# A change to a kernel

A Trainium2 kernel in raw Bass. Each change is traced through the code before it is run; then its result is given, and at the end why.

## The inputs

From the reference program:

~~~python
D_MODEL = 1024
BATCH = 1
SEQ = 256
DEPTH = 2
ATTN_HEADS = 8
HEAD_DIM = 64
ATTN_WIDTH = ATTN_HEADS * HEAD_DIM
CONV_WIDTH = D_MODEL - ATTN_WIDTH
CONV_K = 3
ROPE_DIM = HEAD_DIM // 4
ROPE_THETA = 500000.0
DILATED_PAIRS = ((128, 1), (512, 4), (2048, 16))
SSM_GROUP = 16
SSM_GROUPS = D_MODEL // SSM_GROUP
SSM_STATE = 64
D_FF = ((8 * D_MODEL // 3 + 255) // 256) * 256
N_EXPERTS = 8
TOP_K = 2
D_FF_EXPERT = 7 * D_MODEL // 2
RMS_EPS = 1e-6
N_EVEN = (DEPTH + 1) // 2
N_ODD = DEPTH // 2
EVEN_SPLITS = (ATTN_WIDTH, 2 * ATTN_WIDTH, 3 * ATTN_WIDTH,
               3 * ATTN_WIDTH + CONV_WIDTH, 3 * ATTN_WIDTH + 2 * CONV_WIDTH)
kernel_name = 'hybrid_dilated_conv_s5_moe_trunk'
~~~

The reference program's inputs, by name, type and shape:

~~~text
x: float32 [1, 256, 1024]
c: float32 [1, 1024]
positions: int32 [1, 256]
mod_w: float32 [2, 1024, 6144]
mod_b: float32 [2, 6144]
norm_mix_g: float32 [2, 1024]
norm_ffn_g: float32 [2, 1024]
ev_w_in: float32 [1, 1024, 3072]
ev_conv_w: float32 [1, 3, 512]
ev_w_out: float32 [1, 1024, 1024]
ffn_w_gate: float32 [1, 1024, 2816]
ffn_w_up: float32 [1, 1024, 2816]
ffn_w_down: float32 [1, 2816, 1024]
ssm_a_re: float32 [1, 64, 64]
ssm_a_im: float32 [1, 64, 64]
ssm_log_step: float32 [1, 64]
ssm_b_re: float32 [1, 64, 64, 16]
ssm_b_im: float32 [1, 64, 64, 16]
ssm_c_re: float32 [1, 64, 16, 64]
ssm_c_im: float32 [1, 64, 16, 64]
ssm_d: float32 [1, 1024]
glu_w: float32 [1, 1024, 2048]
glu_b: float32 [1, 2048]
moe_router_w: float32 [1, 1024, 8]
moe_router_b: float32 [1, 8]
moe_w_gate: float32 [1, 8, 1024, 3584]
moe_w_up: float32 [1, 8, 1024, 3584]
moe_w_down: float32 [1, 8, 3584, 1024]
final_norm_g: float32 [1024]
~~~

## The kernel

This version passes the check below. Parts that the changes do not touch are left out, as marked.

~~~python
from contextlib import ExitStack
import numpy as np
import concourse.bass as bass
from concourse import mybir
ALU = mybir.AluOpType
ACT = mybir.ActivationFunctionType
AX = mybir.AxisListType
F32 = mybir.dt.float32
I32 = mybir.dt.int32
P = 128
D = 1024
T = 256
NC = D // P
EPS = 1e-6
HEADS, HEAD = 8, 64
D_FF = 2816
D_FFE = 3584
EXPERTS = 8
FB = 256
FF_UNITS = D_FF // FB
ROUND = 512
ROUNDS = D_FFE // ROUND
BLK = 32
LEAST = 2
SLOT = 128
UPTO = [min(8 * (e + 1), 14 + 2 * e) if e else 8 for e in range(EXPERTS)]
MOST = UPTO[-1]
GATHERS = MOST * BLK // SLOT
GATHERED = [-(-n * BLK // SLOT) for n in UPTO]
GATHER_AT = [range(GATHERED[e - 1] if e else 0, GATHERED[e]) for e in range(EXPERTS)]
GU, DN = 2, 1
STEP = GU + DN
PAIRS = ROUNDS * EXPERTS * STEP
assert T <= 8 * BLK and MOST == 2 * T // BLK + LEAST * (EXPERTS - 2)
GROUPS, GCH, STATES = 64, 16, 64
LB = P // GCH
KB = T // LB
TILES = GROUPS * STATES // P
BATCHES = 4
BT = TILES // BATCHES
RING = 14
PIECE = 2048
W_IN, W_OUT, SSM, GLU = 12, 4, 3 * BATCHES, 8
MORE, MORE_AT = 2, EXPERTS * STEP
MOD_GROUPS = 24
GAP_MODS, ROUTER_MODS = range(19, 22), range(22, MOD_GROUPS)
DENSE = 2 * GAP_MODS.stop + W_IN + W_OUT + 3 * FF_UNITS
PRE = DENSE + SSM + GLU + 2 * len(ROUTER_MODS)
C_ID, C_ROT, C_ONE, C_TRI, C_BIAS, C_IOTA, C_REV, C_INV = 0, 240, 368, 496, 624, 1008, 1136, 1152
C_EPS, C_QUAD = 1153, 1154
C_THR, C_E1, C_E32, C_SID = 1155, 1161, 1169, 1185
C_SEL = 1213
C_ALL = 1341
K_C, K_MODB, K_GAIN, K_CONV, K_D, K_GLUB, K_ARE, K_AIM, K_LS, K_RB, K_RW = 0, 8, 104, 144, 156, 164, 180, 212, 244, 276, 292
K_ALL = 356
MAGIC = 12582912.0
PI_LOW = 3.1415925
def two_pi_parts():
    full = 2 * np.pi
    first = 6.28125
    second = float(np.float32(np.round((full - first) * 2 ** 20) / 2 ** 20))
    return first, second, float(np.float32(full - first - second))
def side_plan():
    uses = {("param", 0): 2, ("param", 1): 2, ("param", 2): 1, ("param", 3): 2, ("param", 4): 2}
    at = {}
    for q in range(BATCHES):
        for s in range(5):
            at.setdefault(5 + 7 * q + s, []).append(("param", q, s))
    segments = [n for n in range(3 * FF_UNITS + 1) if n != 2]
    free = [n for n in segments if n not in at and n < 3 * FF_UNITS]
    for g, n in zip(range(MOD_GROUPS // 2, GAP_MODS.start), free):
        at.setdefault(n, []).append(("rows", g, 0))
    plan, use = {}, 0
# ... lines 74 to 78 left out
PLAN = side_plan()
USE = {(kind, i, s): use for steps in PLAN.values() for kind, i, s, use in steps}
LATE_AT = {n: i for n, steps in PLAN.items() for kind, i, _, _ in steps if kind == "rows"}
assert list(LATE_AT.values()) == list(range(MOD_GROUPS // 2, GAP_MODS.start))
SIDE_USES = sum(2 if kind == "param" and i != 2 else 1 for steps in PLAN.values() for kind, _, i, _ in steps)
ROW_USES = [use for (kind, _, _), use in USE.items() if kind == "rows"]
def psum_count(use):
    return use + 1 - sum(u < use for u in ROW_USES)
def stream_order():
    def mod(a, b):
        return [("mod", i) for i in range(2 * a, 2 * b)]
    order = mod(0, 4) + [("in", w) for w in range(W_IN)] + mod(4, 10) + [("out", w) for w in range(W_OUT)] + mod(10, 12)
    def side(n):
        return [p for kind, g, _, _ in PLAN.get(n, []) if kind == "rows" for p in mod(g, g + 1)]
    for f in range(FF_UNITS):
        order += [("gate", f)] + side(3 * f) + [("up", f)] + side(3 * f + 1)
        if f:
            order += [("down", f - 1)] + side(3 * f + 2)
    return order + [("down", FF_UNITS - 1)] + mod(GAP_MODS.start, GAP_MODS.stop)
# ... lines 98 to 111 left out
PAIR_PLAN = pair_plan()
ORDER = stream_order()
AT = {key: n for n, key in enumerate(ORDER)}
assert len(ORDER) == DENSE
def trunk_kernel(nc, xt_in, pos_in, cols_in, consts_in, ssm_in, dense_in, expert_in, ssm_scr, out):
    ctx = ExitStack()
    with ctx:
        def sb(name, cols, dt=F32):
            return ctx.enter_context(nc.sbuf_tensor(name, [P, cols], dt))
        def sem(name):
            return ctx.enter_context(nc.semaphore(name))
        PS = ctx.enter_context(nc.psum_tensor("PS", [P, 8, 512], F32))
# ... lines 124 to 129 left out
        more = arena[:, MOST * 256:MOST * 256 + MORE * 2 * PIECE]
        extra = arena[:, MOST * 256 + MORE * 2 * PIECE:MOST * 256 + MORE * 2 * PIECE + 1612]
        acc = arena[:, MOST * 256 + MORE * 2 * PIECE + 1612:]
        ssm_par, bb, pows, phasor = acc[:, 0:2048], acc[:, 2048:3072], acc[:, 3072:4096], acc[:, 4096:6144]
        consts = sb("consts", C_ALL)
        cols = sb("cols", K_ALL)
        modc = sb("modc", 96)
        acol = sb("acol", 4 * NC)
        stat = sb("stat", T)
        items = sb("items", EXPERTS, I32)
        m8 = sb("m8", TILES)
        def chunked(b):
            return b.rearrange("p (c t) -> p c t", c=NC)
        A, B, H = chunked(buf_a), chunked(buf_b[:, :]), chunked(buf_h)
        def resid(k):
            return A if k < 2 else B
        def scratch(k):
            return B if k < 2 else A
        ident = consts[:, C_ID:C_ID + P]
        rot = consts[:, C_ROT:C_ROT + P]
        ones = consts[:, C_ONE:C_ONE + P]
        tri = consts[:, C_TRI:C_TRI + P]
        att_bias = consts[:, C_BIAS:C_BIAS + 384]
        iota = consts[:, C_IOTA:C_IOTA + P]
        rev = consts[:, C_REV:C_REV + 16]
        def swap16(rows, a, b):
            at = C_SEL + 32 * (2 * a + b)
            return consts[rows, at:at + 32]
        o = 0
        def take(n):
            nonlocal o
            o += n
            assert o <= 10240
            return work[:, o - n:o]
# ... lines 164 to 175 left out
        f_act, f_hid = take(512), take(1024)
        cz, kc = take(512), stat[:, :]
        o = 0
        ust, vbuf, zbuf, xz = take(2048), take(2048), take(2048), take(4096)
# ... lines 180 to 187 left out
        def take(n):
            nonlocal o
            o += n
            assert o <= 1612
            return extra[:, o - n:o]
        hbuf, hidT, reps = take(256), take(SLOT), take(1024)
        e_act_b, e_hid_b = stat[:, 0:SLOT], stat[:, SLOT:2 * SLOT]
        gtmp, accb, gtb = consts[:, 0:256], consts[:, 496:752], consts[:, 752:1008]
        r = [take(16) for _ in range(7)]
        r2 = [take(2) for _ in range(8)]
        over, nbs = take(48), [take(8) for _ in range(3)]
        slot_of = [take(2) for _ in range(2)]
        mod_bT = cols[:, K_MODB:K_MODB + 96]
        def gain(k):
            return cols[:, K_GAIN + 8 * k:K_GAIN + 8 * k + 8]
        def part(k, which):
            at = 48 * (k // 2) + 24 * (k % 2) + 8 * which
            return modc[:, at:at + 8]
        ssm = [ssm_par[:, i * 512:(i + 1) * 512].rearrange("p (t c) -> p t c", c=GCH) for i in range(4)]
        b_re, b_im, c_re, c_im = ssm
        cond_late, mod_turned = ssm_par[:, 0:NC * 32], ssm_par[:, NC * 32:NC * 32 + P]
        def row_late(n):
            at = NC * 32 + P * (1 + n % 4)
            return ssm_par[:, at:at + P]
        bb_re, bb_im = [bb[:, i * 512:(i + 1) * 512].rearrange("p (t c) -> p t c", c=GCH) for i in range(2)]
        rp_re, rp_im, fp_re, fp_im = [pows[:, i * 256:(i + 1) * 256].rearrange("p (t b) -> p t b", b=LB)
                                      for i in range(4)]
        ph_re, ph_im = [phasor[:, i * 1024:(i + 1) * 1024].rearrange("p (t k) -> p t k", k=KB) for i in range(2)]
        ring_full = [sem(f"ring_full{s}") for s in range(RING)]
        late_turned, cond_moved = sem("late_turned"), sem("cond_moved")
        piece_done = sem("piece_done")
        (cols_loaded, x_loaded, tables_loaded, ssm_loaded, dve_step, pos_loaded,) = [sem(n) for n in "cols_loaded x_loaded tables_loaded ssm_loaded dve_step pos_loaded".split()]
        (act_step, pool_step, cond_exp, cond_ready, dt_ready,) = [sem(n) for n in "act_step pool_step cond_exp cond_ready dt_ready".split()]
        (decay_arg, mag_ready, angle_ready, sines_ready, powers_ready,) = [sem(n) for n in "decay_arg mag_ready angle_ready sines_ready powers_ready".split()]
        (reversed_ready, squares_ready, sumsq_ready, rms_ready, norm_ready, h_ready,) = [sem(n) for n in "reversed_ready squares_ready sumsq_ready rms_ready norm_ready h_ready".split()]
        (x_updated, mod_taken, proj_act, proj_dve, rope_psum,) = [sem(n) for n in "x_updated mod_taken proj_act proj_dve rope_psum".split()]
        (rope_ready, u_padded, scores_ready, masked_ready, negmax_ready,) = [sem(n) for n in "rope_ready u_padded scores_ready masked_ready negmax_ready".split()]
        (exp_ready, probs_ready, pt_psum, pt_ready, pv_ready,) = [sem(n) for n in "exp_ready probs_ready pt_psum pt_ready pv_ready".split()]
        (attn_out, conv_out, gate_act, hid_ready, bsm_ready,) = [sem(n) for n in "attn_out conv_out gate_act hid_ready bsm_ready".split()]
        (ct_ready, cz_ready, param_psum, param_evac, bt_spilled,) = [sem(n) for n in "ct_ready cz_ready param_psum param_evac bt_spilled".split()]
        (ct_spilled, t_spilled, u_turned, u_ready, v_ready,) = [sem(n) for n in "ct_spilled t_spilled u_turned u_ready v_ready".split()]
        (xs_ready, xz_zeroed) = [sem(n) for n in "xs_ready xz_zeroed".split()]
        (y_laid, yd_ready, gelu_ready, sig_ready,) = [sem(n) for n in "y_laid yd_ready gelu_ready sig_ready".split()]
        (logits_ready, htm_psum, htm_ready, picked_ready, gap_ready,) = [sem(n) for n in "logits_ready htm_psum htm_ready picked_ready gap_ready".split()]
        (pick_exp, pos_ready, items_ready, places_ready, sel_ready,) = [sem(n) for n in "pick_exp pos_ready items_ready places_ready sel_ready".split()]
        (e_gather, hg_ready, spread_ready, spread_psum, reps_ready, more_full0, more_full1) = [sem(n) for n in "e_gather hg_ready spread_ready spread_psum reps_ready more_full0 more_full1".split()]
        (hbuf_ready, gu_done, silu_ready, e_hid, hidT_ready,) = [sem(n) for n in "hbuf_ready gu_done silu_ready e_hid hidT_ready".split()]
        (down_done, acc_done, part_zeroed, gate_part, gt_ready,) = [sem(n) for n in "down_done acc_done part_zeroed gate_part gt_ready".split()]
        (e_scat, e_x, final_ready,) = [sem(n) for n in "e_scat e_x final_ready".split()]
        (out_stored,) = [sem(n) for n in "out_stored".split()]
        def slot(n):
            return ring[:, (n % RING) * PIECE:(n % RING + 1) * PIECE]
        def expert_at(rnd, e):
            return (rnd * EXPERTS + e) * STEP
        def pair_slot(n):
            s = PAIR_PLAN[n][0]
            if s < RING // 2:
                return ring[:, 2 * s * PIECE:(2 * s + 2) * PIECE]
            s -= RING // 2
            return more[:, 2 * s * PIECE:(2 * s + 2) * PIECE]
        def pair_sem(n):
            s = PAIR_PLAN[n][0]
            return ring_full[2 * s] if s < RING // 2 else (more_full0, more_full1)[s - RING // 2]
        def pair_full(n):
            s = PAIR_PLAN[n][0]
            dense_uses = sum(m % RING == 2 * s for m in range(PRE)) if s < RING // 2 else 0
            return pair_sem(n), 16 * (dense_uses + sum(PAIR_PLAN[m][0] == s for m in range(n + 1)))
        def mod_cell(g):
            return PS[:, 6 + g // 4 % 2, g % 4 * P:(g % 4 + 1) * P]
        def gap_cell(n):
            return PS[:, 3, n * P:(n + 1) * P]
        def blocks_upto(eng):
            return [eng.value_load(items[0:1, e:e + 1], min_val=LEAST * (e + 1), max_val=UPTO[e]) for e in range(EXPERTS)]
        block = ctx.enter_context(nc.Block())
        @block.sync
        def _(sp):
            def load(n, src):
                if n >= RING:
                    sp.wait_ge(piece_done, n - RING + 1)
                sp.dma_start(slot(n), src).then_inc(ring_full[n % RING], 16)
            for n in range(DENSE):
                load(n, dense_in[n])
            sp.wait_ge(bt_spilled, 16 * BATCHES)
            sp.wait_ge(ct_spilled, 16 * BATCHES)
            sp.wait_ge(t_spilled, 16 * BATCHES)
            for n in range(SSM):
                load(DENSE + n, ssm_scr[n])
            for n in range(GLU):
                load(DENSE + SSM + n, dense_in[DENSE + n])
            for n in range(2 * len(ROUTER_MODS)):
                load(DENSE + SSM + GLU + n, dense_in[DENSE + GLU + n])
            def load_pair(n):
                sp.dma_start(pair_slot(n), expert_in[n]).then_inc(pair_sem(n), 16)
            for n in range(RING // 2):
                sp.wait_ge(piece_done, 1 + max(m for m in range(PRE) if m % RING in (2 * n, 2 * n + 1)))
                load_pair(n)
            sp.wait_ge(items_ready, 1)
            upto = blocks_upto(sp)
            for n in range(RING // 2, PAIRS):
                prior = PAIR_PLAN[n][1]
                if prior is None:
                    sp.wait_ge(e_gather, GATHERS)
                    sp.wait_ge(spread_psum, 1)
                else:
                    step, k = divmod(prior, STEP)
                    rnd, e = divmod(step, EXPERTS)
                    sp.wait_ge(gu_done if k < GU else down_done, upto[e] + upto[-1] * rnd)
                load_pair(n)
        AT_BT, AT_T, AT_CT = DENSE, DENSE + BATCHES, DENSE + 2 * BATCHES
        AT_GLU = DENSE + SSM
        @block.tensor
        def _(pe):
            used = [0]
            def piece():
                n = used[0]
                pe.wait_ge(ring_full[n % RING], 16 * (n // RING + 1))
                used[0] += 1
                return slot(n)
            def k_chunks(w):
                return w.rearrange("p (c n) -> p c n", c=NC)
            def sums(k, bank):
                for cp in range(4):
                    pe.wait_ge(squares_ready, 4 * k + cp + 1)
                    for c in (2 * cp, 2 * cp + 1):
                        mm = pe.matmul(PS[:, bank, 0:T], ones, scratch(k)[:, c, :], start=(c == 0), stop=(c == NC - 1))
                mm.then_inc(sumsq_ready, 1)
            def mod_rows(g, to, cond=cond32):
                for h in range(2):
                    w = piece().rearrange("p (c q n) -> p c q n", c=4, q=4)
                    for c in range(4):
                        for q in range(4):
                            mm = pe.matmul(to[32 * q:32 * q + 32], cond[:, 32 * (4 * h + c):32 * (4 * h + c) + 32], w[:, c, q, :],
                                           start=(h == 0 and c == 0), stop=(h == 1 and c == 3), skip_group_check=True)
                    mm.then_inc(piece_done, 1)
            def spin(n, bank):
                for _ in range(n):
                    pe.matmul(PS[:, bank, 0:T], ident, consts[:, 0:T], start=True, stop=True)
            def dense(bank, moving, chunk_sem=None, chunk_base=0, chunks=1):
                w = k_chunks(piece())
                for j in range(2):
                    for c in range(NC):
                        if chunk_sem is not None and j == 0:
                            pe.wait_ge(chunk_sem, chunk_base + c // chunks + 1)
                        mm = pe.matmul(PS[:, bank, j * T:(j + 1) * T], w[:, c, j * P:(j + 1) * P], moving[:, c, :],
                                       start=(c == 0), stop=(c == NC - 1))
                mm.then_inc(piece_done, 1)
# ... lines 334 to 339 left out
            def rope(s):
                pe.wait_ge(proj_act, s + 1)
                if s >= 2:
                    pe.wait_ge(rope_ready, s - 1)
                src = (qT, kT)[s // 2]
                pe.matmul(PS[:, 3 + s % 2, :], rot, src[:, (s % 2) * 512:(s % 2 + 1) * 512], start=True,
                          stop=True).then_inc(rope_psum, 1)
            for w in range(W_IN):
                if w >= 2:
                    if w - 2 in (8, 9):
                        pe.wait_ge(proj_dve, w - 9)
                    else:
                        pe.wait_ge(proj_act, w - 1)
                bank = 1 + w % 2
                if w in (4, 5):
                    wv = k_chunks(piece())
                    for tt in range(2):
                        for c in range(NC):
                            mm = pe.matmul(PS[:, bank, tt * T:(tt + 1) * T], H[:, c, tt * P:(tt + 1) * P], wv[:, c, :],
                                           start=(c == 0), stop=(c == NC - 1))
                    mm.then_inc(piece_done, 1)
                elif w == 0:
                    dense(bank, H, h_ready, 0)
                else:
                    dense(bank, H)
                if 4 <= w <= 7:
                    rope(w - 4)
            def score(h):
                pe.wait_ge(rope_ready, 4)
                if h >= 2:
                    pe.wait_ge(masked_ready, h - 1)
                r0, ch, bank = HEAD * (h % 2), (h // 2) * T, 3 + h % 2
                pe.matmul(PS[:, bank, 0:128], qT[r0:r0 + 64, ch:ch + 128], kT[r0:r0 + 64, ch:ch + 128],
                          start=True, stop=True)
                pe.matmul(PS[:, bank, 128:384], qT[r0:r0 + 64, ch + 128:ch + 256], kT[r0:r0 + 64, ch:ch + 256],
                          start=True, stop=True).then_inc(scores_ready, 1)
            def turn(h):
                pe.wait_ge(probs_ready, h + 1)
                if h >= 2:
                    pe.wait_ge(pt_ready, h - 1)
                s = sco[:, (h % 2) * 384:(h % 2 + 1) * 384]
                for i in range(3):
                    mm = pe.transpose(PS[:, (5, 0)[h % 2], i * P:(i + 1) * P], s[:, i * P:(i + 1) * P], ident)
                mm.then_inc(pt_psum, 1)
            def attend(h):
                pe.wait_ge(pt_ready, h + 1)
                if h // 2 >= 2:
                    pe.wait_ge(attn_out, h // 2 - 1)
                pt = ptb[:, (h % 2) * 384:(h % 2 + 1) * 384]
                r0, bank = HEAD * (h % 2), 1 + (h // 2) % 2
                pe.matmul(PS[r0:r0 + 64, bank, 0:256], vT[:, h * 64:(h + 1) * 64], pt[:, 0:256], start=True, stop=False,
                          skip_group_check=True)
                pe.matmul(PS[r0:r0 + 64, bank, 128:256], vT[:, 512 + h * 64:512 + (h + 1) * 64], pt[:, 256:384],
                          start=False, stop=True, skip_group_check=True).then_inc(pv_ready, 1)
            pe.wait_ge(proj_act, 10)
            pe.wait_ge(proj_dve, 2)
# ... lines 396 to 417 left out
            def side_bank(u):
                if u >= 2:
                    pe.wait_ge(param_evac, u - 1)
                return 2 + u % 2
            def param_step(q, s, use):
                if s in (0, 1):
                    if s == 0:
                        pe.wait_ge(bsm_ready, q + 1)
                    for half in range(2):
                        bank = side_bank(use + half)
                        for i in range(4):
                            tile, ri = 4 * s + 2 * half + i // 2, i % 2
# ... lines 430 to 452 left out
            def segment(n):
                for kind, i, s, use in PLAN.get(n, []):
                    if kind == "param":
                        param_step(i, s, use)
                    else:
                        mod_rows(i, PS[:, side_bank(use), 0:P], cond_late)
# ... lines 459 to 490 left out
            for g in GAP_MODS:
                mod_rows(g, gap_cell(g - GAP_MODS.start), cond_late)
            pe.wait_ge(h_ready, 3 * NC)
            for gp in range(2):
                for bp in range(2):
# ... lines 496 to 518 left out
            def own(q, slot_, i):
                return PS[32 * i:32 * i + 32, 4 + q, slot_ * P:(slot_ + 1) * P]
# ... lines 521 to 548 left out
            for c in range(NC):
                pe.wait_ge(h_ready, 3 * NC + c + 1)
                for tt in range(2):
                    mm = pe.matmul(PS[:, 5, tt * 8:tt * 8 + 8], H[:, c, tt * P:(tt + 1) * P],
# ... lines 553 to 562 left out
            M = r[5]
            pe.matmul(PS[:, 2, 0:8], tri, M[:, 0:8], start=True, stop=True)
            pe.matmul(PS[:, 2, 8:16], tri, M[:, 8:16], start=True, stop=False)
            pe.matmul(PS[:, 2, 8:16], ones, M[:, 0:8], start=False, stop=True)
            pe.matmul(PS[:, 2, 16:24], ones, M[:, 0:8], start=True, stop=False)
            pe.matmul(PS[:, 2, 16:24], ones, M[:, 8:16], start=False, stop=True).then_inc(pos_ready, 1)
            def gather(g):
                pe.wait_ge(sel_ready, g + 1)
                if g >= 2:
                    pe.wait_ge(hg_ready, g - 1)
                bank = 6 - 2 * (g % 2)
                for c in range(NC):
                    for tt in range(2):
                        mm = pe.matmul(PS[:, bank + c // 4, (c % 4) * SLOT:(c % 4 + 1) * SLOT],
                                       h_tm[:, tt * D + c * P:tt * D + (c + 1) * P],
                                       sel[:, tt * MOST * BLK + g * SLOT:tt * MOST * BLK + (g + 1) * SLOT], start=(tt == 0), stop=(tt == 1))
                mm.then_inc(e_gather, 1)
            def spread_turn():
                pe.wait_ge(spread_ready, 1)
                pe.wait_ge(hg_ready, 4)
                for k in range(8):
                    mm = pe.transpose(PS[:, 4 + k // 4, (k % 4) * P:(k % 4 + 1) * P], spread[:, k * P:(k + 1) * P], ident)
                mm.then_inc(spread_psum, 1)
            def gate_up(at, fresh):
                for c in range(NC):
                    if fresh and c % 4 == 0:
                        pe.wait_ge(*pair_full(at + c // 4))
                    w = pair_slot(at + c // 4)[:, (c % 4) * 1024:(c % 4 + 1) * 1024]
                    for q in range(4):
                        mm = pe.matmul(PS[32 * q:32 * q + 32, 0, 0:256], hbuf[:, c * BLK:(c + 1) * BLK],
                                       w[:, q * 256:(q + 1) * 256], start=(c == 0), stop=(c == NC - 1))
                mm.then_inc(gu_done, 1)
            def e_down(at):
                for ch in range(4):
                    w = pair_slot(at + GU)[:, ch * D:(ch + 1) * D]
                    for q in range(4):
                        mm = pe.matmul(PS[32 * q:32 * q + 32, 1, 0:256], hidT[:, ch * BLK:(ch + 1) * BLK],
                                       w[:, q * 256:(q + 1) * 256], start=(ch == 0), stop=(ch == 3))
                mm.then_inc(down_done, 1)
            def scatter(first=False, last=False):
                for h in range(2):
                    for q in range(4):
                        rows = slice(BLK * q, BLK * q + BLK)
                        mm = pe.matmul(PS[:, 4 + q, h * T:(h + 1) * T], accb[rows, h * P:(h + 1) * P], gtb[rows, :],
                                       start=(first and h == 0), stop=last, skip_group_check=True)
                mm.then_inc(e_scat, 1)
            spin(9, 3)
# ... lines 610 to 614 left out
            for rnd in range(ROUNDS):
                if rnd == ROUNDS - 1:
                    pe.wait_ge(part_zeroed, 1)
                    pe.wait_ge(reps_ready, 1)
                    scatter(first=True)
                for e in range(EXPERTS):
                    at = expert_at(rnd, e)
# ... lines 622 to 626 left out
                    if rnd == 0 and e == 0:
                        pe.wait_ge(hbuf_ready, 1)
                        gate_up(at, True)
                    else:
                        first = upto[-1] * rnd + upto[e - 1] if e else upto[-1] * rnd
                        pe.wait_ge(hbuf_ready, first + 1)
                        pe.wait_ge(e_hid, first)
                        gate_up(at, True)
                        pe.wait_ge(hidT_ready, first)
                        pe.wait_ge(acc_done, first)
# ... lines 637 to 657 left out
            pe.wait_ge(acc_done, upto[-1] * ROUNDS + 1)
            scatter(last=True)
            spin(9, 2)
            sums(4, 0)
        @block.scalar
        def _(act):
            steps = [0]
            def copy(out_ap, in_ap):
                return act.activation(out_ap, in_ap, ACT.Copy)
            act.dma_start(cols[:, :], cols_in).then_inc(cols_loaded, 16)
            act.dma_start(consts[:, :], consts_in).then_inc(tables_loaded, 16)
            act.dma_start(buf_a, xt_in).then_inc(x_loaded, 16)
            act.wait_ge(cols_loaded, 16)
            act.activation(att_st[:, 0:8], cols[:, K_C:K_C + 8], ACT.Exp, scale=-1.0).then_inc(cond_exp, 1)
            act.activation(s_cols[0], cols[:, K_LS:K_LS + 32], ACT.Exp).then_inc(dt_ready, 1)
            def squares(k, wait):
                for cp in range(4):
                    wait(cp)
                    act.activation(scratch(k)[:, 2 * cp:2 * cp + 2, :], resid(k)[:, 2 * cp:2 * cp + 2, :],
                                   ACT.Square).then_inc(squares_ready, 1)
            def root(k, bank):
                act.wait_ge(sumsq_ready, k + 1)
                act.activation(stat[:, :], PS[:, bank, 0:T], ACT.Sqrt, scale=1.0 / D,
                               bias=consts[:, C_EPS:C_EPS + 1]).then_inc(rms_ready, 1)
            def shift(k, chunks=range(NC)):
                for c in chunks:
                    act.wait_ge(norm_ready, NC * k + c + 1)
                    act.activation(H[:, c, :], scratch(k)[:, c, :], ACT.Identity, bias=part(k, 0)[:, c:c + 1]).then_inc(h_ready, 1)
            def x_wait(k):
                return lambda cp: act.wait_ge(x_updated, 8 * (k - 1) + 2 * (cp + 1))
            act.wait_ge(x_loaded, 16)
            squares(0, lambda cp: None)
            act.wait_ge(tables_loaded, 16)
            root(0, 0)
            act.wait_ge(piece_done, AT["mod", 5] + 1)
            act.dma_start(posi, pos_in.partition_broadcast(P).rearrange("p o t -> p (o t)")).then_inc(pos_loaded, 16)
            act.wait_ge(piece_done, AT["mod", 7] + 1)
            act.dma_start(ssm_par[:, :], ssm_in).then_inc(ssm_loaded, 16)
            shift(0)
            act.wait_ge(decay_arg, 1)
            act.activation(s_cols[2], s_cols[1], ACT.Exp).then_inc(mag_ready, 1)
            act.wait_ge(angle_ready, 1)
            act.activation(sinF, ang, ACT.Sin).then_inc(sines_ready, 1)
            act.activation(sin_h, ang, ACT.Sin, scale=0.5).then_inc(sines_ready, 1)
            for w in (0, 1, 2, 3, 4, 5, 6, 7, 10, 11):
                act.wait_ge(piece_done, AT["in", w] + 1)
# ... lines 704 to 714 left out
            def exps(h):
                act.wait_ge(negmax_ready, h + 1)
                s = sco[:, (h % 2) * 384:(h % 2 + 1) * 384]
                nm = att_st[:, 16 + 2 * h:18 + 2 * h]
                l = att_st[:, 32 + 2 * h:34 + 2 * h]
                act.activation(s[:, 0:128], s[:, 0:128], ACT.Exp, bias=nm[:, 0:1], scale=0.125, accum_out=l[:, 0:1])
                act.activation(s[:, 128:384], s[:, 128:384], ACT.Exp, bias=nm[:, 1:2], scale=0.125,
                               accum_out=l[:, 1:2]).then_inc(exp_ready, 1)
            exps(0)
# ... lines 724 to 733 left out
            def param_take(u, out_ap, n, view=None):
                act.wait_ge(param_psum, psum_count(u))
                src = PS[:, 2 + u % 2, 0:n]
                copy(out_ap, src if view is None else view(src)).then_inc(param_evac, 1)
# ... lines 738 to 810 left out
            def take_gathered(g):
                act.wait_ge(e_gather, g + 1)
                bank = 6 - 2 * (g % 2)
                copy(hg[:, g * 1024:(g + 1) * 1024].rearrange("p (j c r) -> p c j r", j=4, c=NC),
                     PS[:, bank:bank + 2, :].rearrange("p b (c j r) -> p (b c) j r", c=4, j=4)).then_inc(hg_ready, 1)
            def silu():
                return act.activation(e_act_b, PS[:, 0, 0:SLOT], ACT.Silu)
# ... lines 818 to 846 left out
        def _(dve):
            steps = [0]
            def link(ins):
                steps[0] += 1
                ins.then_inc(dve_step, 1)
                dve.wait_ge(dve_step, steps[0])
            def tt(o_, a, b, op):
                return dve.tensor_tensor(o_, a, b, op)
            def cmul(o_re, o_im, a_re, a_im, b_re_, b_im_, tmp):
                tt(o_re, a_re, b_re_, ALU.mult)
                link(tt(tmp, a_im, b_im_, ALU.mult))
                link(tt(o_re, o_re, tmp, ALU.subtract))
                tt(o_im, a_re, b_im_, ALU.mult)
                link(tt(tmp, a_im, b_re_, ALU.mult))
                link(tt(o_im, o_im, tmp, ALU.add))
            dve.wait_ge(cond_exp, 1)
            link(dve.tensor_scalar(att_st[:, 8:16], att_st[:, 0:8], 1.0, None, ALU.add))
            link(dve.reciprocal(att_st[:, 8:16], att_st[:, 8:16]))
            tt(cond32.rearrange("p (c n) -> p c n", c=NC), att_st[:, 8:16].unsqueeze(2).broadcast_to([P, NC, 32]),
               cols[:, K_C:K_C + 8].unsqueeze(2).broadcast_to([P, NC, 32]), ALU.mult).then_inc(cond_ready, 1)
            dve.wait_ge(dt_ready, 1)
            are, aim = cols[:, K_ARE:K_ARE + 32], cols[:, K_AIM:K_AIM + 32]
            tt(s_cols[1], are, s_cols[0], ALU.mult).then_inc(decay_arg, 1)
            tt(ang[:, 256:288], aim, s_cols[0], ALU.mult)
            def inv_rms(k):
                dve.wait_ge(rms_ready, k + 1)
                link(dve.reciprocal(stat[:, :], stat[:, :]))
            def gains(k):
                a = acol[:, 8 * k:8 * k + 8]
                link(dve.tensor_scalar(a, part(k, 1), 1.0, None, ALU.add))
                link(tt(a, a, gain(k), ALU.mult))
            def scaled(k):
                for c in range(NC):
                    dve.scalar_tensor_tensor(scratch(k)[:, c, :], resid(k)[:, c, :], acol[:, 8 * k + c:8 * k + c + 1], stat[:, :],
                                             ALU.mult, ALU.mult).then_inc(norm_ready, 1)
            def mod_add(to, n, turned):
                return tt(modc[:, to:to + n], turned[:, 0:32 * n:32], mod_bT[:, to:to + n], ALU.add)
            def mod_take(first, last, turned):
                dve.wait_ge(piece_done, AT["mod", 2 * last + 1] + 1)
                g = first
                while g <= last:
                    upto = min(last, g // 4 * 4 + 3)
                    s = dve.transpose(turned[:, (g - first) * P:(upto + 1 - first) * P],
                                      PS[:, 6 + g // 4 % 2, g % 4 * P:(upto % 4 + 1) * P])
                    g = upto + 1
                link(s)
                mod_add(4 * first, 4 * (last + 1 - first), turned).then_inc(mod_taken, 1)
            def gap_take(groups, pieces, turned):
                dve.wait_ge(piece_done, pieces)
                link(dve.transpose(turned, PS[:, 3, 0:len(groups) * P]))
                mod_add(4 * groups.start, 4 * len(groups), turned).then_inc(mod_taken, 1)
            def mod_late(g):
                dve.wait_ge(param_evac, USE["rows", g, 0] + 1)
                if g > MOD_GROUPS // 2:
                    dve.wait_ge(late_turned, 2 * (g - MOD_GROUPS // 2))
                dve.transpose(mod_turned, row_late(g)).then_inc(late_turned, 1)
                dve.wait_ge(late_turned, 2 * (g - MOD_GROUPS // 2) + 1)
                mod_add(4 * g, 4, mod_turned).then_inc(late_turned, 1)
# ... lines 905 to 911 left out
            link(dve.tensor_copy(ang[:, 0:T], posi))
            link(dve.tensor_scalar(ang[:, 0:T], ang[:, 0:T], consts[:, C_INV:C_INV + 1], None, ALU.mult))
            link(dve.tensor_scalar(ang_k, ang, 1.0 / (2 * np.pi), MAGIC, ALU.mult, ALU.add))
            link(dve.tensor_scalar(ang_k, ang_k, -MAGIC, None, ALU.add))
# ... lines 916 to 929 left out
            link(tt(den, den, t1, ALU.add))
            link(dve.reciprocal(den, den))
            tt(f_re, nr, are, ALU.mult)
            link(tt(t1, ab_im, aim, ALU.mult))
# ... lines 934 to 939 left out
            def tmp3(n):
                return sco[:, 0:TILES * n].rearrange("p (t n) -> p t n", n=n)
            def wide(a, n):
                return a.unsqueeze(2).broadcast_to([P, TILES, n])
            dve.wait_ge(ssm_loaded, 16)
            cmul(bb_re, bb_im, wide(f_re, GCH), wide(f_im, GCH), b_re, b_im, tmp3(GCH))
# ... lines 946 to 968 left out
            def rope(s):
                dve.wait_ge(rope_psum, s + 1)
                if s:
                    dve.wait_ge(rope_ready, s)
                rows = (qT, kT)[s // 2][:, (s % 2) * 512:(s % 2 + 1) * 512].rearrange("p (c t) -> p c t", c=2)
                turned = rtmp.rearrange("p (c t) -> p c t", c=2)
                tt(turned, PS[:, 3 + s % 2, :].rearrange("p (c t) -> p c t", c=2),
                   sinF[:, 0:T].unsqueeze(1).broadcast_to([P, 2, T]), ALU.mult)
                link(tt(rows, rows, cosF[:, 0:T].unsqueeze(1).broadcast_to([P, 2, T]), ALU.mult))
                tt(rows, rows, turned, ALU.add).then_inc(rope_ready, 1)
            for s in range(4):
# ... lines 980 to 986 left out
            def mask(h):
                dve.wait_ge(scores_ready, h + 1)
                if h >= 2:
                    dve.wait_ge(pt_psum, h - 1)
                s = sco[:, (h % 2) * 384:(h % 2 + 1) * 384]
                bank = 3 + h % 2
                mx = att_st[:, 48 + 2 * (h % 2):50 + 2 * (h % 2)]
                link(tt(s, PS[:, bank, 0:384], att_bias, ALU.add))
                dve.tensor_reduce(mx[:, 0:1], s[:, 0:128], AX.X, ALU.max).then_inc(masked_ready, 1)
                link(dve.tensor_reduce(mx[:, 1:2], s[:, 128:384], AX.X, ALU.max))
                dve.tensor_scalar(att_st[:, 16 + 2 * h:18 + 2 * h], mx, -0.125, None, ALU.mult).then_inc(negmax_ready, 1)
            def scale(h):
                dve.wait_ge(exp_ready, h + 1)
                s = sco[:, (h % 2) * 384:(h % 2 + 1) * 384]
                l = att_st[:, 32 + 2 * h:34 + 2 * h]
                link(dve.reciprocal(l, l))
                dve.tensor_scalar(s[:, 0:128], s[:, 0:128], l[:, 0:1], None, ALU.mult)
                dve.tensor_scalar(s[:, 128:384], s[:, 128:384], l[:, 1:2], None, ALU.mult).then_inc(probs_ready, 1)
            def head_pair(j):
                dve.wait_ge(pv_ready, 2 * j + 2)
                dve.tensor_copy(H[:, j, :], PS[:, 1 + j % 2, 0:T]).then_inc(attn_out, 1)
            def conv(c):
                k0 = K_CONV + c
                if c == 0:
                    dve.wait_ge(proj_dve, 2)
                    dve.wait_ge(proj_act, 10)
                y = H[:, 4 + c, :]
                link(dve.tensor_scalar(y, ub[:, c, 0:T], cols[:, k0:k0 + 1], None, ALU.mult))
                link(dve.scalar_tensor_tensor(y, ub[:, c, 1:T + 1], cols[:, k0 + 4:k0 + 5], y, ALU.mult, ALU.add))
                link(dve.scalar_tensor_tensor(y, ub[:, c, 2:T + 2], cols[:, k0 + 8:k0 + 9], y, ALU.mult, ALU.add))
                tt(y, y, bg[:, c * T:(c + 1) * T], ALU.mult).then_inc(conv_out, 1)
# ... lines 1018 to 1027 left out
            def residual(k, ch, src):
                return dve.scalar_tensor_tensor(resid(k)[:, ch, :], src, part(k, 2)[:, ch:ch + 1], resid(k)[:, ch, :],
                                                ALU.mult, ALU.add)
# ... lines 1031 to 1040 left out
            def block_inputs(q):
                if q == 0:
                    dve.wait_ge(reversed_ready, 1)
                else:
                    dve.wait_ge(param_psum, psum_count(USE["param", q - 1, 2]))
                ts = slice(BT * q, BT * (q + 1))
                def v4(a):
                    return a.rearrange("p (t b c) -> p t b c", t=BT, b=LB)
# ... lines 1049 to 1075 left out
                def blocked(a):
                    return a.rearrange("p (k b) -> p b k", b=LB)
# ... lines 1078 to 1101 left out
                def both(a):
                    return a[:, at].unsqueeze(1).broadcast_to([P, 2, 256])
# ... lines 1104 to 1138 left out
            def v2(a):
                return a.rearrange("p (t e) -> p t e", e=EXPERTS)
            def wide2(a):
                return a.unsqueeze(2).broadcast_to([P, 2, EXPERTS])
            logit, eq, first, rest, second, M, place = r
            def best(src, onehot, mx, at):
                link(dve.tensor_reduce(mx, v2(src), AX.X, ALU.max))
                link(tt(v2(eq), v2(src), wide2(mx), ALU.is_equal))
                link(tt(eq, eq, rev, ALU.mult))
                link(dve.tensor_reduce(at, v2(eq), AX.X, ALU.max))
                link(tt(v2(onehot), v2(rev), wide2(at), ALU.is_equal))
# ... lines 1150 to 1157 left out
            link(dve.tensor_scalar(r2[6], r2[5], 1.0, None, ALU.add))
            link(dve.reciprocal(r2[6], r2[6]))
            link(tt(r2[7], r2[5], r2[6], ALU.mult))
            dve.wait_ge(pos_ready, 1)
            few, run, ahead = nbs
            over3 = over.rearrange("p (e n) -> p e n", n=6)
            link(tt(over3, PS[:, 2, 16:24].unsqueeze(2).broadcast_to([P, EXPERTS, 6]),
                    consts[:, C_THR:C_THR + 6].unsqueeze(1).broadcast_to([P, EXPERTS, 6]), ALU.is_gt))
            link(dve.tensor_reduce(few, over3, AX.X, ALU.add))
            link(dve.tensor_tensor_scan(run, ones[:, 0:8], few, 0.0, ALU.mult, ALU.add))
            tt(items[:, 0:EXPERTS], run, consts[:, C_E1:C_E1 + 8], ALU.add).then_inc(items_ready, 1)
            link(tt(ahead, run, few, ALU.subtract))
            dve.wait_ge(picked_ready, 1)
            link(dve.scalar_tensor_tensor(v2(place), ahead.unsqueeze(1).broadcast_to([P, 2, EXPERTS]), float(BLK),
                                          v2(PS[:, 2, 0:16]), ALU.mult, ALU.add))
            link(tt(place, place, consts[:, C_E32:C_E32 + 16], ALU.add))
            link(tt(rest, first, place, ALU.mult))
            link(dve.tensor_reduce(slot_of[0], v2(rest), AX.X, ALU.add))
# ... lines 1176 to 1190 left out
            for k, src in enumerate((slot_of[0], slot_of[1], r2[6], r2[7])):
                for t_ in range(2):
                    s = dve.tensor_scalar(spread[:, (2 * k + t_) * P:(2 * k + t_ + 1) * P], ones, src[:, t_:t_ + 1], None, ALU.mult)
            s.then_inc(spread_ready, 1)
            def col(a, at):
                return a[:, bass.ds(at, 1)]
            def wide_block(a, j):
                return a[:, bass.ds(j * 256, 256)]
            def gate_hid():
                return tt(e_hid_b, e_act_b, PS[:, 0, SLOT:2 * SLOT], ALU.mult)
            def turn_hid():
                return dve.transpose(hidT, e_hid_b)
            def keep(dst, rnd):
                if rnd == 0:
                    return dve.tensor_copy(dst, PS[:, 1, 0:256])
                return tt(dst, dst, PS[:, 1, 0:256], ALU.add)
            def gate_rows(j):
                sid = col(consts, j + C_SID)
                dve.scalar_tensor_tensor(gtb, reps[:, 0:256], sid, reps[:, 512:768], ALU.is_equal, ALU.mult)
                dve.scalar_tensor_tensor(gtmp, reps[:, 256:512], sid, reps[:, 768:1024], ALU.is_equal, ALU.mult).then_inc(gate_part, 1)
                dve.wait_ge(gate_part, j + 1)
                tt(gtb, gtb, gtmp, ALU.add).then_inc(gt_ready, 1)
            def keep_last(j):
                tt(accb, wide_block(acc, j), PS[:, 1, 0:256], ALU.add).then_inc(acc_done, 1)
# ... lines 1215 to 1241 left out
                    if rnd == ROUNDS - 1:
                        dve.wait_ge(e_scat, j + 1)
                        keep_last(j - 1)
                        dve.wait_ge(gt_ready, j)
                        gate_rows(j - 1)
            dve.wait_ge(down_done, blocks * ROUNDS)
            dve.wait_ge(e_scat, blocks + 1)
            keep_last(blocks - 1)
            dve.wait_ge(gt_ready, blocks)
            gate_rows(blocks - 1)
            dve.wait_ge(e_scat, blocks + 2)
            dve.wait_ge(mod_taken, 5)
            for q in range(4):
                for h in range(2):
                    s = residual(3, 2 * q + h, PS[:, 4 + q, h * T:(h + 1) * T])
                s.then_inc(e_x, 1)
            inv_rms(4)
            for c in range(NC):
                dve.scalar_tensor_tensor(H[:, c, :], B[:, c, :], gain(4)[:, c:c + 1], stat[:, :], ALU.mult,
                                         ALU.mult).then_inc(final_ready, 1)
        @block.gpsimd
        def _(pool):
            steps = [0]
            def link(ins):
                steps[0] += 1
                ins.then_inc(pool_step, 1)
                pool.wait_ge(pool_step, steps[0])
            def tt(o_, a, b, op):
                return pool.tensor_tensor(o_, a, b, op)
            pool.memset(ub[:, :, 0:2], 0.0).then_inc(u_padded, 1)
            pool.wait_ge(powers_ready, 1)
            pool.memset(rp_re[:, :, 7:8], 1.0)
            pool.memset(rp_im[:, :, 7:8], 0.0)
            for b in range(7):
                pool.tensor_copy(rp_re[:, :, b], fp_re[:, :, 6 - b])
                s = pool.tensor_copy(rp_im[:, :, b], fp_im[:, :, 6 - b])
            s.then_inc(reversed_ready, 1)
            pool.wait_ge(h_ready, 2 * NC)
            link(pool.memset(cz, 0.0))
            c4 = cz.rearrange("p (r t g c) -> p r t g c", r=2, t=BT, g=2)
            out4 = ct_out.rearrange("p (t r b c) -> p r t b c", t=BT, r=2, b=LB)
            tmp = buf_b[:, 1024:2048].rearrange("p (t b c) -> p t b c", t=BT, b=LB)
            for q in range(BATCHES):
# ... lines 1285 to 1295 left out
                if q:
                    pool.wait_ge(ct_spilled, 16 * q)
                pr, pi = [a[:, ts, :].unsqueeze(3).broadcast_to([P, BT, LB, GCH]) for a in (fp_re, fp_im)]
                cr, ci = [a[:, ts, :].unsqueeze(2).broadcast_to([P, BT, LB, GCH]) for a in (c_re, c_im)]
                tt(out4[:, 0], cr, pr, ALU.mult)
                link(tt(tmp, ci, pi, ALU.mult))
# ... lines 1302 to 1305 left out
                pool.tensor_scalar(out4[:, 1], out4[:, 1], -1.0, None, ALU.mult).then_inc(ct_ready, 1)
            pool.wait_ge(h_ready, 3 * NC)
            pool.wait_ge(t_spilled, 16 * BATCHES)
            pool.memset(xs[:, :, :, 0:1], 0.0).then_inc(xz_zeroed, 1)
# ... lines 1310 to 1314 left out
            def load_block(j):
                return pool.tensor_copy(hbuf, hg[:, bass.ds(j * 256, 256)])
# ... lines 1317 to 1334 left out
def shape_constants():
    t = np.zeros((P, C_ALL), np.float32)
    t[:, C_ID:C_ID + P] = np.eye(P)
    rope = HEAD // 4
    for m in range(P):
        d = m % HEAD
        if d < rope // 2:
            t[m + rope // 2, C_ROT + m] = -1.0
        elif d < rope:
            t[m - rope // 2, C_ROT + m] = 1.0
        if d < rope:
            t[m, C_INV] = np.float32(500000.0) ** np.float32(-2.0 * (d % (rope // 2)) / rope)
    t[:, C_ONE:C_ONE + P] = 1.0
    t[:, C_TRI:C_TRI + P] = np.triu(np.ones((P, P)), 1)
    dist = np.arange(T)[:, None] - np.arange(T)[None, :]
    many = sum(((dist >= 0) & (dist <= w) & (dist % dil == 0)).astype(int) for w, dil in ((128, 1), (512, 4), (2048, 16)))
    bias = np.where(many > 0, 8.0 * np.log(np.maximum(many, 1)), -1e30)
    t[:, C_BIAS:C_BIAS + 128] = bias[:128, :128]
    t[:, C_BIAS + 128:C_BIAS + 384] = bias[128:, :]
    t[:, C_IOTA:C_IOTA + P] = np.arange(P)
    t[:, C_REV:C_REV + 16] = np.tile(8 - np.arange(8), 2)
    t[:, C_EPS] = EPS
    for a in range(2):
        for b in range(2):
            for r in range(P):
                if r // 16 % 2 == a:
                    t[r, C_SEL + 32 * (2 * a + b) + 16 * b + r % 16] = 1.0
    t[::32, C_QUAD] = 1.0
    t[:, C_THR:C_THR + 6] = BLK * np.arange(LEAST, 8)
    t[:, C_E1:C_E1 + 8] = LEAST * (1 + np.arange(8))
    t[:, C_E32:C_E32 + 16] = np.tile(LEAST * BLK * np.arange(8), 2)
    t[:, C_SID:C_SID + MOST] = BLK * np.arange(MOST)[None, :] + np.arange(P)[:, None] % BLK
    return t
def kernel(x, c, positions, mod_w, mod_b, norm_mix_g, norm_ffn_g, ev_w_in, ev_conv_w, ev_w_out, ffn_w_gate, ffn_w_up,
           ffn_w_down, ssm_a_re, ssm_a_im, ssm_log_step, ssm_b_re, ssm_b_im, ssm_c_re, ssm_c_im, ssm_d, glu_w, glu_b,
           moe_router_w, moe_router_b, moe_w_gate, moe_w_up, moe_w_down, final_norm_g):
    import concourse.bacc as bacc
    from concourse.bass_utils import run_bass_kernel_spmd
    def columns(a):
        return np.asarray(a).reshape(-1, P).T
    def rows_in(w):
        w = np.asarray(w)
        return w.reshape(NC, P, w.shape[1] // FB, FB).transpose(2, 1, 0, 3).reshape(-1, P, PIECE)
    def rows_down(w):
        w = np.asarray(w)
        return w.reshape(w.shape[0] // FB, 2, P, D).transpose(0, 2, 1, 3).reshape(-1, P, PIECE)
    def states(a):
        a = np.asarray(a)[np.arange(GROUPS).reshape(2, 4, 4, 2).transpose(0, 3, 1, 2).ravel()]
        a = a.reshape((TILES, P) + a.shape[2:])
        return np.moveaxis(a, 0, 1).reshape(P, -1)
# ... lines 1385 to 1393 left out
    def quarters(w):
        return w.reshape(EXPERTS, NC, P, ROUNDS, 4, P).transpose(3, 0, 2, 1, 4, 5)
# ... lines 1396 to 1400 left out
    small = np.concatenate([
# ... lines 1402 to 1405 left out
        np.broadcast_to(np.tile(np.asarray(moe_router_b)[0], 2), (P, 16)),
# ... lines 1407 to 1410 left out
    arrays = {
        "xt": np.asarray(x)[0].T.reshape(NC, P, T).transpose(1, 0, 2).reshape(P, -1),
        "positions": np.asarray(positions), "small": small, "consts": shape_constants(), "ssm_small": ssm_small,
        "dense_stream": dense_stream, "expert_stream": expert_stream,
    }
    arrays = {"in_" + n: np.ascontiguousarray(a) for n, a in arrays.items()}
    nc = bacc.Bacc("TRN2", target_bir_lowering=False, num_devices=1, dynamic_dma_scratch_size=1024)
    args = [nc.dram_tensor(n, a.shape, mybir.dt.from_np(a.dtype), kind="ExternalInput").ap() for n, a in arrays.items()]
    ssm_scr = nc.dram_tensor("ssm_scratch", (SSM, P, PIECE), F32, kind="Internal").ap()
    out = nc.dram_tensor("out_t", (P, NC * T), F32, kind="ExternalOutput").ap()
# ... lines 1421 to 1424 left out
~~~

## The check

Each version is built for the chip and then run in the instruction-level simulator with its race detector on. The run must end, and the outputs must be finite and agree with the reference within bounds. A version can fail by a data race, a semaphore race, a deadlock, NaN or inf, wrong values, a read of memory that it has not written, or a refusal by the build. The simulator fills memory that was never written with NaN and refuses most reads of bytes that still belong to an earlier tile.

## Change 1, to the kernel above

~~~diff
--- before.py
+++ after.py
@@ -219,7 +219,7 @@
         (cols_loaded, x_loaded, tables_loaded, ssm_loaded, dve_step, pos_loaded,) = [sem(n) for n in "cols_loaded x_loaded tables_loaded ssm_loaded dve_step pos_loaded".split()]
         (act_step, pool_step, cond_exp, cond_ready, dt_ready,) = [sem(n) for n in "act_step pool_step cond_exp cond_ready dt_ready".split()]
         (decay_arg, mag_ready, angle_ready, sines_ready, powers_ready,) = [sem(n) for n in "decay_arg mag_ready angle_ready sines_ready powers_ready".split()]
-        (reversed_ready, squares_ready, sumsq_ready, rms_ready, norm_ready, h_ready,) = [sem(n) for n in "reversed_ready squares_ready sumsq_ready rms_ready norm_ready h_ready".split()]
+        (reversed_ready, squares_ready, inv_ready, inv_spread, sumsq_ready, rms_ready, norm_ready, h_ready,) = [sem(n) for n in "reversed_ready squares_ready inv_ready inv_spread sumsq_ready rms_ready norm_ready h_ready".split()]
         (x_updated, mod_taken, proj_act, proj_dve, rope_psum,) = [sem(n) for n in "x_updated mod_taken proj_act proj_dve rope_psum".split()]
         (rope_ready, u_padded, scores_ready, masked_ready, negmax_ready,) = [sem(n) for n in "rope_ready u_padded scores_ready masked_ready negmax_ready".split()]
         (exp_ready, probs_ready, pt_psum, pt_ready, pv_ready,) = [sem(n) for n in "exp_ready probs_ready pt_psum pt_ready pv_ready".split()]
@@ -254,6 +254,9 @@
             return pair_sem(n), 16 * (dense_uses + sum(PAIR_PLAN[m][0] == s for m in range(n + 1)))
         def mod_cell(g):
             return PS[:, 6 + g // 4 % 2, g % 4 * P:(g % 4 + 1) * P]
+        def inv_all(k):
+            bank, at = ((0, 256), (2, 256), (0, 256), (4, 0), (0, 256))[k]
+            return PS[:, bank, at:at + T]
         def gap_cell(n):
             return PS[:, 3, n * P:(n + 1) * P]
         def blocks_upto(eng):
@@ -309,8 +312,15 @@
                 for cp in range(4):
                     pe.wait_ge(squares_ready, 4 * k + cp + 1)
                     for c in (2 * cp, 2 * cp + 1):
-                        mm = pe.matmul(PS[:, bank, 0:T], ones, scratch(k)[:, c, :], start=(c == 0), stop=(c == NC - 1))
+                        for q in range(4):
+                            mm = pe.matmul(PS[32 * q:32 * q + 32, bank, 0:T // 4], ones[:, 0:32], scratch(k)[:, c, q * (T // 4):(q + 1) * (T // 4)],
+                                           start=(c == 0), stop=(c == NC - 1))
                 mm.then_inc(sumsq_ready, 1)
+                pe.wait_ge(inv_ready, k + 1)
+                for q in range(4):
+                    mm = pe.matmul(inv_all(k)[:, q * (T // 4):(q + 1) * (T // 4)], ones[32 * q:32 * q + 32, :], stat[32 * q:32 * q + 32, 0:T // 4],
+                                   start=True, stop=True)
+                mm.then_inc(inv_spread, 1)
             def mod_rows(g, to, cond=cond32):
                 for h in range(2):
                     w = piece().rearrange("p (c q n) -> p c q n", c=4, q=4)
@@ -677,7 +687,7 @@
                                    ACT.Square).then_inc(squares_ready, 1)
             def root(k, bank):
                 act.wait_ge(sumsq_ready, k + 1)
-                act.activation(stat[:, :], PS[:, bank, 0:T], ACT.Sqrt, scale=1.0 / D,
+                act.activation(stat[:, 0:T // 4], PS[:, bank, 0:T // 4], ACT.Sqrt, scale=32.0 * 32.0 / D,
                                bias=consts[:, C_EPS:C_EPS + 1]).then_inc(rms_ready, 1)
             def shift(k, chunks=range(NC)):
                 for c in chunks:
@@ -870,14 +880,15 @@
             tt(ang[:, 256:288], aim, s_cols[0], ALU.mult)
             def inv_rms(k):
                 dve.wait_ge(rms_ready, k + 1)
-                link(dve.reciprocal(stat[:, :], stat[:, :]))
+                dve.reciprocal(stat[:, 0:T // 4], stat[:, 0:T // 4]).then_inc(inv_ready, 1)
+                dve.wait_ge(inv_spread, k + 1)
             def gains(k):
                 a = acol[:, 8 * k:8 * k + 8]
                 link(dve.tensor_scalar(a, part(k, 1), 1.0, None, ALU.add))
                 link(tt(a, a, gain(k), ALU.mult))
             def scaled(k):
                 for c in range(NC):
-                    dve.scalar_tensor_tensor(scratch(k)[:, c, :], resid(k)[:, c, :], acol[:, 8 * k + c:8 * k + c + 1], stat[:, :],
+                    dve.scalar_tensor_tensor(scratch(k)[:, c, :], resid(k)[:, c, :], acol[:, 8 * k + c:8 * k + c + 1], inv_all(k),
                                              ALU.mult, ALU.mult).then_inc(norm_ready, 1)
             def mod_add(to, n, turned):
                 return tt(modc[:, to:to + n], turned[:, 0:32 * n:32], mod_bT[:, to:to + n], ALU.add)
@@ -1257,7 +1268,7 @@
                 s.then_inc(e_x, 1)
             inv_rms(4)
             for c in range(NC):
-                dve.scalar_tensor_tensor(H[:, c, :], B[:, c, :], gain(4)[:, c:c + 1], stat[:, :], ALU.mult,
+                dve.scalar_tensor_tensor(H[:, c, :], B[:, c, :], gain(4)[:, c:c + 1], inv_all(4), ALU.mult,
                                          ALU.mult).then_inc(final_ready, 1)
         @block.gpsimd
         def _(pool):
@@ -1353,7 +1364,7 @@
     t[:, C_BIAS + 128:C_BIAS + 384] = bias[128:, :]
     t[:, C_IOTA:C_IOTA + P] = np.arange(P)
     t[:, C_REV:C_REV + 16] = np.tile(8 - np.arange(8), 2)
-    t[:, C_EPS] = EPS
+    t[:, C_EPS] = EPS * 32 * 32
     for a in range(2):
         for b in range(2):
             for r in range(P):
~~~

### Trace

1. The diff, hunk by hunk.
   - Semaphores `inv_ready` and `inv_spread` are added.
   - `inv_all(k)` names 256 fp32 columns: bank 0 at 256 (k = 0, 2, 4), bank 2 at 256 (k = 1), bank 4 at 0 (k = 3).
   - `sums` now writes four 32-partition strips of 64 columns, then waits on `inv_ready`, runs four K=32 matmuls from `stat` into `inv_all(k)`, and increments `inv_spread`.
   - `root` handles 64 columns, with scale `32.0 * 32.0 / D`.
   - `inv_rms` inverts 64 columns, increments `inv_ready` and waits on `inv_spread`.
   - `scaled` and the final norm read `inv_all` in PSUM instead of `stat`.
   - `C_EPS` is multiplied by 1024.

2. Arithmetic. `ones[:, 0:32]` against token quarter q gives PS[32q+i, bank, j] = the sum of squares of token 64q+j, the same for i = 0..31. `root` uses scale 1024/1024 = 1 and bias 1024·EPS, so it gives sqrt(1024·(sum/1024 + EPS)) = 32·rms. The reciprocal is 1/(32·rms). The spread sums 32 equal rows, giving 1/rms in column 64q+j on all 128 partitions. The values are right, and the printed `C_EPS` use is scaled to match.

3. Strips of `sums`. For c=0 the four matmuls have start=True, and for c=7 stop=True. The outputs sit in quadrants 0, 1, 2 and 3. By the Trainium skill's PSUM page, `first_mm` clears the bank only on the quadrants it writes, so q=1 does not clear q=0's bits. All have K=128, hence a single row tile with four column tiles, which may share a bank. `mm.then_inc(sumsq_ready, 1)` is on q=3 of c=7. Matmuls complete in program order, so that increment covers all 32.

4. Initialisation. Does anything read the part of `stat` that is no longer written? The spread reads `stat[32*q:32*q+32, 0:T // 4]`, and `root` writes columns 0:64 on all partitions. The printed normalisation reads of the full width became `inv_all(k)`, and its 4·64 = 256 columns are all written. Closed.

5. Ordering of `stat` and the bank. ACT waits `sumsq_ready >= k+1`, DVE waits `rms_ready >= k+1`, PE waits `inv_ready >= k+1`, and DVE waits `inv_spread >= k+1`. For k=0 all reach 1, for k=2 they reach 3, for k=4 they reach 5. ACT's read of the sums is therefore finished before the spread writes the same bank. `link` was removed from `inv_rms` with its own step count, so `dve_step` stays consistent. The reciprocal's consumer is now PE, covered by `inv_ready`.

6. Operand legality. `scalar_tensor_tensor` takes `resid` or `B` from SBUF and `inv_all` from PSUM, which is only one PSUM tensor input. The spread uses SBUF operands starting at 0, 32, 64 and 96 with an fp32 PSUM output of 64 columns inside one bank. Each operand is individually legal.

7. The four spread matmuls together. They are

   `mm = pe.matmul(inv_all(k)[:, q * (T // 4):(q + 1) * (T // 4)], ones[32 * q:32 * q + 32, :], stat[32 * q:32 * q + 32, 0:T // 4], start=True, stop=True)`

   For k=0:
   - q=0: SBUF rows 0:32, row tile 0, bank 0 columns 256:320, partitions 0:128.
   - q=1: SBUF rows 32:64, row tile 32, bank 0 columns 320:384, partitions 0:128.
   - q=2: row tile 64, bank 0 columns 384:448.
   - q=3: row tile 96, bank 0 columns 448:512.

   All four write every quadrant of bank 0. Does queue order keep them apart? The Trainium skill's TensorE page says matmuls on different row tiles run concurrently, about 4 ns apart at start. Completion in order does not make these disjoint in time. The PSUM page says different row tiles may not access one bank at the same time, and reports a collision for such writes at four or more fp32 columns. Here each has 64. Disjoint columns do not help, because the hazard is per bank and quadrant.

8. Is there a wait between q=0 and q=1? The only wait is `pe.wait_ge(inv_ready, k + 1)`, ahead of the loop. The only increment is `mm.then_inc(inv_spread, 1)`, after q=3. Nothing separates the four. `start=True` adds a clear of the bank's bits, harmless for values since nothing accumulates.

9. Comparison with `scatter`. It too uses row tiles, `accb[rows, ...]` with rows 32q, but its output is `PS[:, 4 + q, ...]`: q=0 bank 4, q=1 bank 5, q=2 bank 6, q=3 bank 7. Its h=1 trip returns to bank 4 with the same row tile 0. Each row tile there keeps its own bank; the new loop does not.

10. Aliases at k=4. `ones` is consts 368:496, `gtmp` is 0:256 and `accb` starts at 496, so `ones` is intact. `e_act_b` and `e_hid_b` share `stat`; `root(4)` writes it after `sumsq_ready` 5, which follows `e_x` work and all expert blocks. Bank 0 was last used by gate/up, already consumed. Closed.

11. Reuse of `inv_all` banks. For k=0, the input projections use banks 1 and 2, and bank 0 returns in `turn(1)`, after the projections needed all of H. For k=2, `GAP_MODS` use bank 3, and `pe.wait_ge(h_ready, 3 * NC)` follows. For k=3, router matmuls use bank 5 while DVE may still read bank 4. The writes that share that chunk loop are in lines left out, so nothing is concluded there.

12. Blocking. PE now stops in `sums` until DVE reaches `inv_rms(k)`. If DVE first waited on a later PE piece, for example in `mod_take`, that would be a cycle. For k=4, DVE has only `e_scat` and `e_x` work before `inv_rms(4)`; PE's last scatter precedes `sums(4, 0)`, so no cycle there. The calls for k = 0 to 3 are in lines left out, so a cycle there is possible but not shown.

13. Weighing. The arithmetic, the handshakes and the operands hold. The fault that the printed lines show is step 7: four row tiles write one PSUM bank and the same quadrants with nothing between them, first at k=0 and at every norm after. A deadlock at a hidden call site is the second possibility, and a check that does not model row-tile concurrency would let the version pass. The forecast is a PSUM bank conflict in the spread.

Verdict before the run: it fails with a data race (chance of passing: 35 in 100).

### Result

The version failed with a data race.

~~~text
PsumBankConflict: PSUM bank conflict (core 0): PE WRITE(PS) and the earlier PE WRITE(PS) both use PSUM bank 0, partitions 0-31, and nothing orders them: the earlier instruction is PE instruction #97 and engine PE is only synchronized with PE instructions through #96. PSUM collision: two Tensor Engine matmuls from different row tiles (stationary operands at SBUF partitions 0 and 32, tiling mode 32x128) write the same PSUM bank quadrant (partitions 0-127 and 0-127) without ordering. The PE array runs different row tiles of one tiling mode concurrently; on trn2 this is NRT error 1004 (PSUM_COLLISION) at 4 or more fp32 columns per matmul and silently wrong sums at 1-2 columns.
Prior Instruction I-895 :  PE Matmult wait:S[inv_ready]>=1 out=[dt.float32@PS_set+256:[[4096, 128], [1, 64]]] in=[dt.float32@stat_set:[[256, 32], [1, 64]], dt.float32@consts_set+368:[[1341, 32], [1, 128]]] start_tensor_calc=True stop_tensor_calc=True tile_size=(32, 128) tile_position=(0, 0) 
Current Instruction I-896 :  PE Matmult out=[dt.float32@PS_set+320:[[4096, 128], [1, 64]]] in=[dt.float32@stat_set+8192:[[256, 32], [1, 64]], dt.float32@consts_set+43280:[[1341, 32], [1, 128]]] start_tensor_calc=True stop_tensor_calc=True tile_size=(32, 128) tile_position=(32, 0) 
~~~

## Trying a fix

Steps 7 and 8 found this fault. The message names the k=0 spread matmuls for q=0 and q=1: PE instruction #97 (I-895, stationary at partition 0) and I-896 (partition 32), both in bank 0. One repair is a completion wait between row tiles, with the DVE count raised to match.

~~~diff
--- before.py
+++ after.py
@@ -319,7 +319,8 @@
                 pe.wait_ge(inv_ready, k + 1)
                 for q in range(4):
-                    mm = pe.matmul(inv_all(k)[:, q * (T // 4):(q + 1) * (T // 4)], ones[32 * q:32 * q + 32, :], stat[32 * q:32 * q + 32, 0:T // 4],
-                                   start=True, stop=True)
-                mm.then_inc(inv_spread, 1)
+                    if q:
+                        pe.wait_ge(inv_spread, 4 * k + q)
+                    pe.matmul(inv_all(k)[:, q * (T // 4):(q + 1) * (T // 4)], ones[32 * q:32 * q + 32, :], stat[32 * q:32 * q + 32, 0:T // 4],
+                              start=True, stop=True).then_inc(inv_spread, 1)
             def mod_rows(g, to, cond=cond32):
                 for h in range(2):
@@ -882,5 +883,5 @@
                 dve.wait_ge(rms_ready, k + 1)
                 dve.reciprocal(stat[:, 0:T // 4], stat[:, 0:T // 4]).then_inc(inv_ready, 1)
-                dve.wait_ge(inv_spread, k + 1)
+                dve.wait_ge(inv_spread, 4 * (k + 1))
             def gains(k):
                 a = acol[:, 8 * k:8 * k + 8]
~~~

Each spread matmul now starts only after the previous row tile has completed, and DVE waits for 4, 8, 12, 16 and 20, matching four increments per norm. Columns and values stay as traced. The new self-waits cannot block, since each counts only earlier matmuls. The remaining risk is at k = 1 to 3, where left-out lines may hold a wait cycle or another access to bank 2, 0 or 4 while DVE reads `inv_all`; that risk is moderate. Chance of passing: 77 in 100.

The patched version passed the check.

The patched version passed, though it was not run on a chip. The three waits between the spread matmuls cure the fault: no two row tiles are in flight together in the bank. They give up the overlap of those four matmuls and nothing else of the change. The pass also settles the forecast's guess at left-out lines for k = 1 to 3: in the simulator no wait cycle or bank clash shows.

## Why change 1 failed

The deciding rule is on the Trainium skill's PSUM page: TensorE writes from different row tiles of one tiling mode may not go to one bank and quadrant at the same time, and disjoint columns do not help. Before the change these lines were safe because `sums` contracted over all 128 partitions, a single row tile, and no spread existed. A chip would be harmed: the page measured error 1004 at four or more fp32 columns; this kernel itself was not run there.

The trace in hindsight. Steps 7 and 8 decided it.

Step 12 is false where it says that for k=4 "DVE has only `e_scat` and `e_x` work before `inv_rms(4)`"; the code also prints `dve.wait_ge(mod_taken, 5)` there, an increment that DVE itself makes. Its conclusion of no cycle stands.

Step 12 left a deadlock for k = 0 to 3 open, and step 11 a bank 4 clash at k=3, both on left-out lines. The patched version keeps the handshake's chain and the `inv_all` banks, and it passed, so in the simulator neither occurs. Step 13's possibility of a check that ignores row tiles is ruled out by the first run. That run stopped before testing the arithmetic of step 2; the patched version leaves the arithmetic unchanged, and its pass bears it out.

To carry over. When a matmul is split into strips of the contraction rows (operands at partitions 0, 32, 64, 96), check that no two row tiles of one tiling mode write the same PSUM bank and quadrant unless a completion wait or an explicit drain stands between them; a bank for each row tile is the simple way. Disjoint columns and queue order do not separate them; a full 128-row contraction, with a stationary operand that is zero outside the wanted 32 rows, would avoid the row tiles.
